# A change to a kernel

A Trainium2 kernel in Tile. Each change is traced through the code before it is run; then its result is given, and at the end why.

## The inputs

From the reference program:

~~~python
D_MODEL = 2048
BATCH = 1
SEQ = 256
DEPTH = 1
MIX_WIDTH = D_MODEL
POOL_WIDTH = MIX_WIDTH // 2
POOL_WINDOWS = (2, 4, 8, 16)
POOL_GROUP = POOL_WIDTH // len(POOL_WINDOWS)
ATTN_WIDTH = MIX_WIDTH - POOL_WIDTH
HEAD_DIM = 128
N_HEADS = ATTN_WIDTH // HEAD_DIM
DILATED_PATTERNS = ((128, 1), (512, 4), (2048, 16))
MAX_WINDOW = max(w for w, _ in DILATED_PATTERNS)
Q_BLOCK = 128
IN_WIDTH = POOL_WIDTH + 3 * ATTN_WIDTH
D_FF = 4 * D_MODEL
NORM_EPS = 1e-6
N_MEM = 256
D_MIX = D_MODEL
D_DELTA = D_MIX // 2
D_CONV = D_MIX - D_DELTA
DN_HEADS = 8
DN_HEAD_DIM = D_DELTA // DN_HEADS
DN_CONV_W = 4
DN_CHUNK = 64
CF_CONV_W = 31
XA_HEADS = 4
XA_HEAD_DIM = D_MODEL // XA_HEADS
D_FF_2 = 4 * D_MODEL
EPS = 1e-6
D_IN = 4 * D_DELTA + 2 * DN_HEADS + 2 * D_CONV
_drawn_inputs = setup_inputs
def setup_inputs(seed=0):
    out = dict(first_inputs(seed))
    for name, value in second_inputs(seed + 1).items():
        if name != "x":
            out[name + "_2"] = value
    return out
def setup_inputs(seed=0):
    import zlib
    import numpy as np
    out = dict(_drawn_inputs(seed))
    spreads = {}
    factors = {'norm_mix_g_2': 3.596,
     'dn_norm_g_2': 8.0,
     'cf_dw_b_2': 3.221,
     'cf_ln_g_2': 20.3,
     'cf_ln_b_2': 23.556,
     'norm_xa_g_2': 8.0,
     'norm_mem_g_2': 8.0,
     'norm_mlp_g_2': 12.62,
     'norm_final_g_2': 22.649}
    for name, (base, spread) in spreads.items():
        noise = np.random.default_rng([zlib.crc32(name.encode()), seed]).standard_normal(out[name].shape)
        drawn = base * np.exp(spread * noise) if base else spread * noise
        out[name] = __import__('jax').numpy.asarray(drawn.astype(out[name].dtype))
    for name, factor in factors.items():
        out[name] = (out[name] * factor).astype(out[name].dtype)
    return out
~~~

## The kernel

This version passes the check below. Parts that the changes do not touch are left out, as marked.

~~~python
import math
from contextlib import ExitStack
import numpy as np
import concourse.bacc as bacc
import concourse.bass as bass
import concourse.tile as tile
from concourse import mybir
from concourse.bass_utils import run_bass_kernel_spmd
F32 = mybir.dt.float32
F32R = mybir.dt.float32r
I32 = mybir.dt.int32
AF = mybir.ActivationFunctionType
ALU = mybir.AluOpType
AX = mybir.AxisListType
D = 2048
T = 256
KT = D // 128
EPS = 1e-6
HEADS = 8
WINDOWS = (2, 4, 8, 16)
# ... lines 21 to 26 stand in the diff
    ("g_fin", 16), ("g_mix2", 16), ("g_dn", 1), ("cf_b", 8), ("ln_g", 8), ("ln_b", 8),
    ("g_xa", 16), ("g_mem", 16), ("g_mlp2", 16), ("g_fin2", 16),
    ("dn_w", 96), ("cf_w", 248), ("a_log", 8), ("dt_bias", 8),
# ... lines 30 to 36 left out
CON_COLS = [
    ("ident", 128), ("dist", 384), ("logc", 384), ("tri", 128), ("mid", 128),
    ("after", 128), ("causal", 128), ("winv", 16),
# ... lines 40 to 46 left out
def shape_constants():
    p = np.arange(128)
    c = np.zeros((128, NCON), np.float32)
    def put(name, v):
        o, w = CON_OFF[name]
        c[:, o:o + w] = v
# ... lines 53 to 66 left out
def build(ctx, tc, a):
    nc = tc.nc
    PSUM = bass.MemoryType.PSUM
    cp = ctx.enter_context(tc.tile_pool(name="cp", bufs=1))
    wp = ctx.enter_context(tc.tile_pool(name="wp", bufs=3))
    p2 = ctx.enter_context(tc.tile_pool(name="p2", bufs=50))
    tp = ctx.enter_context(tc.tile_pool(name="tp", bufs=3))
    mm = ctx.enter_context(tc.tile_pool(name="mm", bufs=4, space=PSUM))
    sm = ctx.enter_context(tc.tile_pool(name="sm", bufs=4, space=PSUM))
    dp = ctx.enter_context(tc.tile_pool(name="dp", bufs=1, space=bass.MemoryType.DRAM))
    X = cp.tile([128, KT, T], F32, name="X")
    vec = cp.tile([128, NVEC], F32, name="vec")
    con = cp.tile([128, NCON], F32, name="con")
    ones = cp.tile([128, 1], F32, name="ones")
    avg = cp.tile([128, 128], F32, name="avg")
    def V(name, i=None, n=1):
        o, w = VEC_OFF[name]
        if i is None:
            return vec[:, o:o + w]
        return vec[:, o + i:o + i + n]
    def C(name):
        o, w = CON_OFF[name]
        return con[:, o:o + w]
    ident = C("ident")
    def big(dt=F32, name="b"):
        return p2.tile([128, 512], dt, name=name, tag="p2")
    class Packed:
        def __init__(self, n, name):
            self.t = [big(F32, name) for _ in range((n + 1) // 2)]
# ... lines 96 to 102 stand in the diff
        return tp.tile([128, w], F32, name=tag, tag=f"{tag}{w}", bufs=bufs)
    def psum(name="ps"):
        return sm.tile([128, 512], F32, name=name, tag="sm")
    def mul(out, x, y, eng=None):
        (eng or nc.vector).tensor_mul(out, x, y)
    def add(out, x, y, eng=None):
        (eng or nc.vector).tensor_add(out, x, y)
    def stt(out, x, s, y, op0, op1):
        nc.vector.scalar_tensor_tensor(out=out, in0=x, scalar=s, in1=y, op0=op0, op1=op1)
    def wload(src):
        raw = wp.tile([128, 1024], F32, name="raw", tag="raw", bufs=5)
        nc.sync.dma_start(out=raw, in_=src)
        hi = wp.tile([128, 1024], F32R, name="wH", tag="wH", bufs=3)
        nc.scalar.copy(hi, raw)
        lo = wp.tile([128, 1024], F32R, name="wL", tag="wL", bufs=3)
        nc.vector.tensor_sub(lo, raw, hi.bitcast(F32))
        return hi, lo
    def split(src, scale=None, name="a"):
        t = big(F32R, name)
        if scale is None:
            nc.scalar.copy(t[:, :256], src)
            nc.vector.tensor_sub(t[:, 256:], src, t[:, :256].bitcast(F32))
        else:
            nc.scalar.activation(t[:, :256], src, AF.Copy, scale=scale)
            stt(t[:, 256:], src, scale, t[:, :256].bitcast(F32), ALU.mult, ALU.subtract)
        return t
    def halves(ps, p=128):
        c = tmp("c")
        nc.scalar.copy(c[:p], ps[:p, 256:])
# ... lines 132 to 137 stand in the diff
            ps = {f: mm.tile([128, 512], F32, name="mm", tag="mm") for f in group}
            for kg in range(nkg):
                for f in group:
                    hi, lo = wload(W(f, kg))
                    for k in range(8):
                        x = at[kg * 8 + k]
                        first = kg == 0 and k == 0
                        last = kg == nkg - 1 and k == 7
                        w = slice(k * 128, k * 128 + 128)
                        nc.tensor.matmul(ps[f], lhsT=hi[:, w], rhs=x, start=first, stop=False)
                        nc.tensor.matmul(ps[f][:, :256], lhsT=lo[:, w], rhs=x[:, :256],
# ... lines 149 to 154 stand in the diff
            for kg in range(8):
                hi, lo = wload(W(n, kg))
                for k in range(2):
                    x = at[kg * 2 + k]
                    first = kg == 0 and k == 0
                    last = kg == 7 and k == 1
                    w = slice(k * 512, k * 512 + 512)
                    for t in range(2):
                        xh = x[:, t * 128:t * 128 + 128]
                        xl = x[:, 256 + t * 128:256 + t * 128 + 128]
# ... lines 165 to 172 stand in the diff
        nc.vector.tensor_scalar(out=ri, in0=v.bitcast(I32), scalar1=1, scalar2=None,
                                op0=ALU.logical_shift_right)
        nc.vector.tensor_scalar(out=ri, in0=ri, scalar1=-1, scalar2=RSQRT_SEED,
                                op0=ALU.mult, op1=ALU.add)
        h = tiny(w, "h")
        nc.vector.tensor_scalar(out=h, in0=v, scalar1=-0.5, scalar2=None, op0=ALU.mult)
        t = tiny(w, "t")
        for _ in range(3):
            mul(t, r, r)
            mul(t, t, h)
            stt(r, t, 1.5, r, ALU.add, ALU.mult)
        return r
    class Stat:
        def __init__(self):
            self.acc = long("acc")
            self.n = 0
        def add_sq(self, src, scale=1.0):
            if self.n == 0:
                nc.scalar.activation(self.acc, src, AF.Square, scale=scale)
            else:
                q = tmp("sq")
                nc.scalar.activation(q, src, AF.Square, scale=scale)
                add(self.acc, self.acc, q, nc.gpsimd)
            self.n += 1
        def mean(self, n, eps=EPS):
            ps = psum()
            for t in range(2):
                nc.tensor.matmul(ps[:, t:t + 1], lhsT=self.acc[:, t * 128:t * 128 + 128], rhs=ones,
                                 start=True, stop=True)
            v = tiny(2, "v")
            nc.vector.tensor_scalar(out=v, in0=ps[:, :2], scalar1=1.0 / n, scalar2=eps,
                                    op0=ALU.mult, op1=ALU.add)
            return v
        def rstd(self, n):
            return rsqrt(self.mean(n), 2)
    def bcast(r):
        ps = psum()
        for t in range(2):
            nc.tensor.matmul(ps[:, t * 128:t * 128 + 128], lhsT=r[:, t:t + 1].to_broadcast([128, 128]),
                             rhs=ident, start=True, stop=True)
        b = long("rb")
        nc.scalar.copy(b, ps[:, :256])
        return b
# ... lines 216 to 226 left out
    at = [in_stage(k, V("g_mix", k), st) for k in range(KT)]
    r1 = st.rstd(D)
    r1b = bcast(r1)
# ... lines 230 to 235 left out
    def evac_u(f, ps):
# ... lines 237 to 255 left out
        if f % 2 == 1:
            for o in range(2):
# ... lines 258 to 262 left out
                nc.scalar.activation(yp[i], po[:, :256], AF.Copy, scale=V("pool_scale", i))
                stp.add_sq(yp[i])
            dcur.clear()
    gemm_f(lambda f, kg: a["w_in_f"][f, kg], [[f] for f in range(8)], at, evac_u)
    vt = [[None, None], [None, None]]
    def evac_v(n, t, ps):
        vt[t][n] = big(F32, "v")
        nc.scalar.activation(vt[t][n], ps, AF.Copy, scale=r1[:, t:t + 1])
    gemm_t(lambda n, kg: a["w_in_t"][n, kg], range(2), at, evac_v)
    ymix = [None] * 16
    def norm_out(raw, gname, st, base):
        rb = bcast(st.rstd(1024))
        for i in range(8):
            y = tmp("t")
            stt(y, raw[i], V(gname, i), rb, ALU.mult, ALU.mult)
            ymix[base + i] = split(y)
    norm_out(yp, "g_pool", stp, 0)
# ... lines 280 to 285 stand in the diff
        stt(t, C("dist"), -SLOPES[h], C("logc"), ALU.mult, ALU.add)
        ps = psum()
        nc.tensor.matmul(ps[:, :128], lhsT=q[:, :128], rhs=k[:, :128], start=True, stop=True)
        nc.tensor.matmul(ps[:, 128:384], lhsT=q[:, 128:], rhs=k, start=True, stop=True)
        stt(t, ps[:, :384], 128.0 ** -0.5, t, ALU.mult, ALU.add)
        m = tiny(2, "m")
        nc.vector.reduce_max(m[:, 0:1], t[:, :128], axis=AX.X)
        nc.vector.reduce_max(m[:, 1:2], t[:, 128:], axis=AX.X)
        nm = tiny(2, "nm")
        nc.vector.tensor_scalar(out=nm, in0=m, scalar1=-1.0, scalar2=None, op0=ALU.mult)
        p = big(F32, "ap")[:, :384]
        l = tiny(2, "l")
        nc.scalar.activation(p[:, :128], t[:, :128], AF.Exp, bias=nm[:, 0:1], accum_out=l[:, 0:1])
        nc.scalar.activation(p[:, 128:], t[:, 128:], AF.Exp, bias=nm[:, 1:2], accum_out=l[:, 1:2])
# ... lines 300 to 310 stand in the diff
        nc.tensor.matmul(po[:, 128:256], lhsT=vt[1][h // 4][:, c], rhs=pts[:, 256:], start=False, stop=True)
        nc.scalar.copy(ya[h], po[:, :256])
        sta.add_sq(ya[h])
    def evac_qk(f, ps):
        h, is_k = f % 8, f >= 16
        s = halves(ps)
        if not is_k:
            qk[h] = big(F32, "qk")
# ... lines 319 to 327 stand in the diff
    def residual(gain, rb=None, after=None):
        st = Stat()
        nxt = [None] * KT
        def evac(f, ps):
            s = halves(ps)
            if rb is not None:
                mul(s, s, rb)
            add(X[:, f, :], X[:, f, :], s)
            if gain is not None:
                nxt[f] = split(X[:, f, :], gain(f))
            st.add_sq(X[:, f, :])
            if after is not None:
                after(f)
        return evac, nxt, st
    ev, at, st = residual(lambda f: V("g_mlp", f))
    gemm_f(lambda f, kg: a["w_out_f"][f, kg], SPLIT4, ymix, ev)
    def mlp(w1, w2, at, st, gain, after=None):
        r = st.rstd(D)
        rr = tiny(2, "rr")
        mul(rr, r, r)
# ... lines 348 to 367 left out
    mul(gg, V("g_fin"), V("g_mix2"))
    stg = Stat()
    at, st = mlp("w_up_f", "w_down_f", at, st, lambda f: gg[:, f:f + 1],
                 lambda f: stg.add_sq(X[:, f, :], V("g_fin", f)))
    r1 = st.rstd(D)
    m2 = stg.mean(D, 0.0)
    v2 = tiny(2, "v2")
    mul(v2, r1, r1)
    mul(v2, v2, m2)
    nc.vector.tensor_scalar(out=v2, in0=v2, scalar1=EPS, scalar2=None, op0=ALU.add)
    r2 = rsqrt(v2, 2)
    mul(r2, r2, r1)
    r1b = bcast(r1)
    cb = bcast(r2)
    half_w = cp.tile([128, 345], F32, name="half_w")
    o = VEC_OFF["dn_w"][0]
    nc.vector.tensor_scalar(out=half_w[:, :344], in0=vec[:, o:o + 344], scalar1=0.5, scalar2=None,
                            op0=ALU.mult)
    nc.vector.tensor_scalar(out=half_w[:, 344:345], in0=V("g_dn"), scalar1=0.5, scalar2=None,
                            op0=ALU.mult)
# ... lines 388 to 412 stand in the diff
        return x.rearrange("p (t h) -> p t h", t=2)
    def ts(out, x, s1, s2, o0, o1=None):
        if o1 is None:
# ... lines 416 to 516 stand in the diff
            nc.tensor.matmul(sc[:, t * 256:t * 256 + 256], lhsT=kq[h][:, t * 128:t * 128 + 128],
# ... lines 518 to 526 stand in the diff
        x = tmp("xc")
        mul(x, s, cb, nc.gpsimd)
        yv = tmp("yc")
        nc.scalar.activation(yv, x, AF.Copy, scale=half_w[:, f * 4 + 3:f * 4 + 4])
        for j in range(1, 4):
            stt(yv[:, j:], x[:, :256 - j], half_w[:, f * 4 + 3 - j:f * 4 + 4 - j], yv[:, j:],
                ALU.mult, ALU.add)
        th = tmp("th")
        nc.scalar.activation(th, yv, AF.Tanh)
        if kind == 0:
            kq[h] = big(F32, "kq")
            out = kq[h][:, 256:]
# ... lines 539 to 559 stand in the diff
                nc.scalar.dma_start(
                    out=db[i, b * 4:b * 4 + 4].rearrange("u s c -> s u c"),
                    in_=MT[b].rearrange("p (u c) -> p u c", u=4)[32 * i:32 * i + 32, :, 32 * i:32 * i + 32])
        tb = wp.tile([64, 1024], F32, name="tb", tag="raw", bufs=5)
        nc.scalar.dma_start(out=tb, in_=db.rearrange("i u s c -> (i u) (s c)"))
        xb = wp.tile([64, 1024], F32, name="xb", tag="raw", bufs=5)
        nc.gpsimd.memset(xb, 0.0)
# ... lines 567 to 605 stand in the diff
                                     start=True, stop=True)
# ... lines 607 to 623 stand in the diff
                                 rhs=xt[64:128, u, 64:128], start=True, stop=True)
# ... lines 625 to 661 stand in the diff
        F = rsqrt(so, 2)
# ... lines 663 to 676 stand in the diff
        mul(x, s, cb, nc.gpsimd)
# ... lines 678 to 725 stand in the diff
    def evac_vm(n, t, ps):
# ... lines 727 to 756 stand in the diff
    sx = tiny(2, "sx")
    ts(sx, rx, 512.0 ** -0.5, None, ALU.mult)
# ... lines 759 to 764 stand in the diff
        for t in range(2):
            ps = psum()
            for j in range(4):
                nc.tensor.matmul(ps[:, :256], lhsT=qx[4 * h + j][:, t * 128:t * 128 + 128], rhs=km[4 * h + j],
                                 start=j == 0, stop=j == 3)
            m = tiny(1, "xm")
            nc.vector.reduce_max(m, ps[:, :256], axis=AX.X)
            mul(m, m, nsx[:, t:t + 1])
            l = tiny(1, "xl")
            pt_ = p[:, t * 256:t * 256 + 256]
# ... lines 775 to 780 stand in the diff
                nc.tensor.transpose(pp[:, m_ * 256 + t * 128:m_ * 256 + t * 128 + 128],
# ... lines 782 to 787 stand in the diff
                nc.tensor.matmul(po[:, :256], lhsT=vm[m_][h][:, j * 128:j * 128 + 128],
                                 rhs=pT[:, m_ * 256:m_ * 256 + 256], start=m_ == 0, stop=m_ == 1)
            xo[4 * h + j] = split(po[:, :256])
    def evac_q(f, ps):
        c = tmp("c")
        nc.scalar.copy(c, ps[:, 256:])
        if f % 2 == 0:
            qx[f] = big(F32, "qx")
            qx[f + 1] = qx[f][:, 256:]
# ... lines 797 to 804 stand in the diff
    rb = bcast(st.rstd(D))
    for f in range(16):
        o = tmp("t")
        stt(o, X[:, f, :], V("g_fin2", f), rb, ALU.mult, ALU.mult)
# ... lines 809 to 822 left out
def arrange(i):
# ... lines 824 to 839 left out
    return {
        "xT": feat(i["x"][0]),
        "memT": feat(i["mem_2"][0]).reshape(128, KT * T),
        "vec": np.ascontiguousarray(np.concatenate([parts[n] for n, _ in VEC_COLS], axis=1)),
# ... lines 844 to 850 left out
        "w_ba": np.ascontiguousarray(
            w_in2[:, 4096:4112].reshape(KT, 128, 16).transpose(1, 0, 2)).reshape(128, 256),
# ... lines 853 to 858 left out
def kernel(**inputs):
    arrays = arrange(inputs)
    nc = bacc.Bacc("TRN2", target_bir_lowering=False, num_devices=1)
# ... lines 862 to 868 stand in the diff
    o = r.results[0]["out"]
    return np.ascontiguousarray(o.transpose(1, 0, 2).reshape(D, T).T).reshape(1, T, D)
~~~

## The check

Each version is built for the chip and then run in the instruction-level simulator with its race detector on. The run must end, and the outputs must be finite and agree with the reference within bounds. A version can fail by a data race, a semaphore race, a deadlock, NaN or inf, wrong values, a read of memory that it has not written, or a refusal by the build. The simulator fills memory that was never written with NaN and refuses most reads of bytes that still belong to an earlier tile. Tile gives a tile its slot at its first write; tiles of one tag take their slots in the order in which the code first writes them, while other ready work may be reordered; a deadlock over slots is found when the kernel is built. The race detector takes semaphore waits and drains, with what follows from them, as order. Queue order serves between TensorE's matmuls and transposes, except in the row-tile case below; on another engine it does not order a compute instruction's write after an earlier compute instruction's read, whatever the distance. It also counts as data races, when nothing orders them, two engines on one PSUM bank and 32-partition quadrant, reads included; two matmuls from different row tiles of one tiling mode into one bank and quadrant; and two Pool instructions in which different Q7 cores both read or both write the same 16 partitions, the cores being counted from each operand's start partition. A wait on an engine's compute instruction covers its earlier compute instructions. Most reads of SBUF or PSUM bytes last written under another tensor's name are refused, padding included.

## Change 1, to the kernel above

~~~diff
--- before.py
+++ after.py
@@ -21,6 +21,7 @@
 PATTERNS = ((128, 1), (512, 4), (2048, 16))
 SLOPES = [2.0 ** (-8.0 * (h + 1) / HEADS) for h in range(HEADS)]
 NEG = -1.0e30
+NT = 14
 RSQRT_SEED = 0x5F3759DF
 VEC_COLS = [
     ("g_mix", 16), ("pool_scale", 8), ("g_pool", 8), ("g_attn", 8), ("g_mlp", 16),
@@ -96,7 +97,7 @@
         def __getitem__(self, i):
             return self.t[i // 2][:, (i % 2) * 256:(i % 2) * 256 + 256]
     def tmp(name="t", w=256, dt=F32):
-        return tp.tile([128, w], dt, name=name, tag="t", bufs=20)
+        return tp.tile([128, w], dt, name=name, tag="t", bufs=NT)
     def long(name):
         return tp.tile([128, 256], F32, name=name, tag="long", bufs=8)
     def tiny(w, tag="y", bufs=8):
@@ -132,6 +133,25 @@
         s = tmp("s")
         add(s[:p], ps[:p, :256], c[:p])
         return s
+    class Queue:
+        def __init__(self, width):
+            self.width, self.todo, self.active = width, [], []
+        def put(self, task):
+            self.todo.append(task)
+        def step(self):
+            while self.todo and len(self.active) < self.width:
+                self.active.append(self.todo.pop(0))
+            for g in list(self.active):
+                if next(g, STOP) is STOP:
+                    self.active.remove(g)
+        def drain(self):
+            while self.todo or self.active:
+                self.step()
+    STOP = object()
+    queues = []
+    def pump():
+        for q in queues:
+            q.step()
     def gemm_f(W, groups, at, evac):
         nkg = len(at) // 8
         for group in groups:
@@ -149,6 +169,7 @@
                                          start=False, stop=last)
             for f in group:
                 evac(f, ps[f])
+                pump()
     def gemm_t(W, ns, at, evac):
         for n in ns:
             ps = [mm.tile([128, 512], F32, name="mt", tag="mm") for _ in range(2)]
@@ -165,8 +186,11 @@
                         nc.tensor.matmul(ps[t], lhsT=xh, rhs=hi[:, w], start=first, stop=False)
                         nc.tensor.matmul(ps[t], lhsT=xh, rhs=lo[:, w], start=False, stop=False)
                         nc.tensor.matmul(ps[t], lhsT=xl, rhs=hi[:, w], start=False, stop=last)
+                if kg % 2 == 1 and kg < 7:
+                    pump()
             for t in range(2):
                 evac(n, t, ps[t])
+            pump()
     def rsqrt(v, w):
         r = tiny(w, "r")
         ri = r.bitcast(I32)
@@ -280,6 +304,8 @@
     qk = {}
     ya = Packed(8, "ya")
     sta = Stat()
+    attn_q = Queue(2)
+    queues.append(attn_q)
     def attention(h):
         q, k = qk[h][:, :256], qk[h][:, 256:]
         t = big(F32, "at")[:, :384]
@@ -300,11 +326,13 @@
         nc.vector.reciprocal(l, l)
         nc.scalar.activation(p[:, :128], p[:, :128], AF.Copy, scale=l[:, 0:1])
         nc.scalar.activation(p[:, 128:], p[:, 128:], AF.Copy, scale=l[:, 1:2])
+        yield
         pt = psum()
         for j in range(3):
             nc.tensor.transpose(pt[:, j * 128:j * 128 + 128], p[:, j * 128:j * 128 + 128], ident)
         pts = big(F32, "apt")[:, :384]
         nc.vector.tensor_copy(pts, pt[:, :384])
+        yield
         c = slice((h % 4) * 128, (h % 4) * 128 + 128)
         po = psum()
         nc.tensor.matmul(po[:, :256], lhsT=vt[0][h // 4][:, c], rhs=pts[:, :256], start=True, stop=False)
@@ -319,9 +347,10 @@
         o = 256 if is_k else 0
         mul(qk[h][:, o:o + 256], s, r1b)
         if is_k:
-            attention(h)
+            attn_q.put(attention(h))
     order = [[f] for h in range(8) for f in (8 + h, 16 + h)]
     gemm_f(lambda f, kg: a["w_in_f"][f, kg], order, at, evac_qk)
+    attn_q.drain()
     norm_out(ya, "g_attn", sta, 8)
     SPLIT4 = [[0, 1, 2, 3]] + [[f] for f in range(4, 16)]
     ALLF = [[f] for f in range(16)]
@@ -388,25 +417,6 @@
     hln = cp.tile([128, 16], F32, name="hln")
     o = VEC_OFF["ln_g"][0]
     nc.vector.tensor_scalar(out=hln, in0=vec[:, o:o + 16], scalar1=0.5, scalar2=None, op0=ALU.mult)
-    wba = tmp("wba")
-    nc.sync.dma_start(out=wba, in_=a["w_ba"])
-    wbaH = tmp("wbaH", dt=F32R)
-    nc.scalar.copy(wbaH, wba)
-    wbaL = tmp("wbaL", dt=F32R)
-    nc.vector.tensor_sub(wbaL, wba, wbaH.bitcast(F32))
-    ps = mm.tile([128, 512], F32, name="mba", tag="mm")
-    for k in range(KT):
-        w = slice(k * 16, k * 16 + 16)
-        nc.tensor.matmul(ps[:16], lhsT=wbaH[:, w], rhs=at[k], start=k == 0, stop=False)
-        nc.tensor.matmul(ps[:16, :256], lhsT=wbaL[:, w], rhs=at[k][:, :256], start=False, stop=k == KT - 1)
-    s = halves(ps, 16)
-    baT = tmp("t")
-    mul(baT[:16], s[:16], cb[:16])
-    ps = psum()
-    for t in range(2):
-        nc.tensor.transpose(ps[:, t * 16:t * 16 + 16], baT[:16, t * 128:t * 128 + 128], ident[:16, :16])
-    ba = cp.tile([128, 2, 16], F32, name="ba")
-    nc.vector.tensor_copy(ba, ps[:, :32].rearrange("p (t c) -> p t c", t=2))
     def keep(name, w=16):
         return cp.tile([128, w], F32, name=name)
     def v28(x):
@@ -416,101 +426,115 @@
             nc.vector.tensor_scalar(out=out, in0=x, scalar1=s1, scalar2=None, op0=o0)
         else:
             nc.vector.tensor_scalar(out=out, in0=x, scalar1=s1, scalar2=s2, op0=o0, op1=o1)
-    beta = keep("beta")
-    nc.scalar.activation(v28(beta), ba[:, :, 0:8], AF.Tanh, scale=0.5)
-    ts(beta, beta, 0.5, 0.5, ALU.mult, ALU.add)
-    y = keep("y")
-    for t in range(2):
-        add(y[:, t * 8:t * 8 + 8], ba[:, t, 8:16], V("dt_bias"))
-    e = keep("e")
-    nc.scalar.activation(e, y, AF.Abs)
-    nc.scalar.activation(e, e, AF.Exp, scale=-1.0)
-    z = keep("z")
-    ts(z, e, 2.0, None, ALU.add)
-    nc.vector.reciprocal(z, z)
-    mul(z, z, e)
-    z2 = keep("z2")
-    mul(z2, z, z)
-    pl = keep("pl")
-    ts(pl, z2, 1.0 / 17.0, 1.0 / 15.0, ALU.mult, ALU.add)
-    for n in (13, 11, 9, 7, 5, 3, 1):
-        mul(pl, pl, z2)
-        ts(pl, pl, 1.0 / n, None, ALU.add)
-    mul(pl, pl, z)
-    ts(y, y, 0.0, None, ALU.max)
-    stt(y, pl, 2.0, y, ALU.mult, ALU.add)
-    ea = keep("ea", 8)
-    nc.scalar.activation(ea, V("a_log"), AF.Exp)
-    gl = keep("gl")
-    for t in range(2):
-        stt(gl[:, t * 8:t * 8 + 8], y[:, t * 8:t * 8 + 8], -1.0, ea, ALU.mult, ALU.mult)
-    ps = psum()
-    nc.tensor.matmul(ps[:, 0:16], lhsT=C("mid"), rhs=gl, start=True, stop=True)
-    nc.tensor.matmul(ps[:, 16:32], lhsT=C("tri"), rhs=gl, start=True, stop=True)
-    nc.tensor.matmul(ps[:, 32:48], lhsT=C("after"), rhs=gl, start=True, stop=True)
-    gmid = keep("gmid")
-    nc.vector.tensor_copy(gmid, ps[:, 0:16])
-    eg = keep("eg", 32)
-    nc.scalar.activation(eg, ps[:, 16:48], AF.Exp)
+    wba = tmp("wba")
+    nc.sync.dma_start(out=wba, in_=a["w_ba"])
+    wb = big(F32R, "wb").rearrange("p (k c) -> p k c", k=KT)
+    w3 = wba.rearrange("p (k c) -> p k c", k=KT)
+    nc.scalar.copy(wb[:, :, 0:16], w3)
+    nc.vector.tensor_sub(wb[:, :, 16:32], w3, wb[:, :, 0:16].bitcast(F32))
+    ps = mm.tile([128, 512], F32, name="mba", tag="mm")
+    for k in range(KT):
+        nc.tensor.matmul(ps[:16], lhsT=wb[:, k, 0:16], rhs=at[k], start=k == 0, stop=False)
+        nc.tensor.matmul(ps[:16, :256], lhsT=wb[:, k, 16:32], rhs=at[k][:, :256], start=False,
+                         stop=k == KT - 1)
+    s = halves(ps, 16)
+    baT = tmp("t")
+    mul(baT[:16], s[:16], cb[:16])
+    beta, gmid, eg = keep("beta"), keep("gmid"), keep("eg", 32)
     Dt = [big(F32, "Dt") for _ in range(4)]
-    for b in range(4):
+    def gates():
         ps = psum()
-        for j in range(4):
-            u = b * 4 + j
-            nc.tensor.matmul(ps[:, j * 128:j * 128 + 128],
-                             lhsT=gmid[:, u:u + 1].to_broadcast([128, 128]), rhs=ident,
-                             start=True, stop=True)
-        for j in range(4):
-            u = b * 4 + j
-            c = slice(j * 128, j * 128 + 128)
-            stt(Dt[b][:, c], ps[:, c], gmid[:, u:u + 1], C("causal"), ALU.subtract, ALU.add)
-        nc.scalar.activation(Dt[b], Dt[b], AF.Exp)
-    kq = {}
-    vT = Packed(8, "vT")
-    vtok = {}
-    rqk = keep("rqk", 32)
+        for t in range(2):
+            nc.tensor.transpose(ps[:, t * 16:t * 16 + 16], baT[:16, t * 128:t * 128 + 128], ident[:16, :16])
+        ba = keep("ba", 32)
+        nc.vector.tensor_copy(ba, ps[:, :32])
+        b3 = ba.rearrange("p (t c) -> p t c", t=2)
+        nc.scalar.activation(v28(beta), b3[:, :, 0:8], AF.Tanh, scale=0.5)
+        ts(beta, beta, 0.5, 0.5, ALU.mult, ALU.add)
+        y, e, z, z2, pl, gl = (keep(n) for n in ("y", "e", "z", "z2", "pl", "gl"))
+        for t in range(2):
+            add(y[:, t * 8:t * 8 + 8], b3[:, t, 8:16], V("dt_bias"))
+        nc.scalar.activation(e, y, AF.Abs)
+        nc.scalar.activation(e, e, AF.Exp, scale=-1.0)
+        ts(z, e, 2.0, None, ALU.add)
+        nc.vector.reciprocal(z, z)
+        mul(z, z, e)
+        mul(z2, z, z)
+        ts(pl, z2, 1.0 / 17.0, 1.0 / 15.0, ALU.mult, ALU.add)
+        for n in (13, 11, 9, 7, 5, 3, 1):
+            mul(pl, pl, z2)
+            ts(pl, pl, 1.0 / n, None, ALU.add)
+        mul(pl, pl, z)
+        ts(y, y, 0.0, None, ALU.max)
+        stt(y, pl, 2.0, y, ALU.mult, ALU.add)
+        ea = keep("ea", 8)
+        nc.scalar.activation(ea, V("a_log"), AF.Exp)
+        for t in range(2):
+            stt(gl[:, t * 8:t * 8 + 8], y[:, t * 8:t * 8 + 8], -1.0, ea, ALU.mult, ALU.mult)
+        yield
+        ps = psum()
+        nc.tensor.matmul(ps[:, 0:16], lhsT=C("mid"), rhs=gl, start=True, stop=True)
+        nc.tensor.matmul(ps[:, 16:32], lhsT=C("tri"), rhs=gl, start=True, stop=True)
+        nc.tensor.matmul(ps[:, 32:48], lhsT=C("after"), rhs=gl, start=True, stop=True)
+        nc.vector.tensor_copy(gmid, ps[:, 0:16])
+        nc.scalar.activation(eg, ps[:, 16:48], AF.Exp)
+        for b in range(4):
+            yield
+            ps = psum()
+            for j in range(4):
+                u = b * 4 + j
+                nc.tensor.matmul(ps[:, j * 128:j * 128 + 128],
+                                 lhsT=gmid[:, u:u + 1].to_broadcast([128, 128]), rhs=ident,
+                                 start=True, stop=True)
+            for j in range(4):
+                u = b * 4 + j
+                c = slice(j * 128, j * 128 + 128)
+                stt(Dt[b][:, c], ps[:, c], gmid[:, u:u + 1], C("causal"), ALU.subtract, ALU.add)
+            nc.scalar.activation(Dt[b], Dt[b], AF.Exp)
+    delta_q = Queue(3)
+    queues.append(delta_q)
+    delta_q.put(gates())
+    def rescale():
+        for f in range(16):
+            stt(X[:, f, :], X[:, f, :], V("g_fin", f), r1b, ALU.mult, ALU.mult)
+            if f % 2:
+                yield
+    kq, vT = {}, {}
     MT = [big(F32, "MT") for _ in range(4)]
     AT = [big(F32, "AT") for _ in range(4)]
     kd = [big(F32, "kd") for _ in range(2)]
-    bk = keep("bk")
-    bk2 = keep("bk2")
-    nk = keep("nk")
-    kds = keep("kds", 8)
     vtk = [big(F32, "vtk") for _ in range(4)]
+    hs = [keep(f"hs{h}") for h in range(8)]
     def U(tiles, u):
         return tiles[u // 4][:, (u % 4) * 128:(u % 4) * 128 + 128]
     def unit(h, t):
         return t * 8 + h
     def prep(h):
+        pv = psum()
+        for t in range(2):
+            nc.tensor.transpose(pv[:, t * 128:t * 128 + 128], vT[h][:, t * 128:t * 128 + 128], ident)
         ps = psum()
-        for j in range(2):
-            for t in range(2):
-                nc.tensor.transpose(ps[:, j * 256 + t * 128:j * 256 + t * 128 + 128],
-                                    kq[h][:, j * 256 + t * 128:j * 256 + t * 128 + 128], ident)
+        for j in range(4):
+            nc.tensor.transpose(ps[:, j * 128:j * 128 + 128], kq[h][:, j * 128:j * 128 + 128], ident)
         ss = tiny(4, "ss")
-        for j in range(2):
-            for t in range(2):
-                q = tmp("sqt", 128)
-                nc.scalar.activation(q, ps[:, j * 256 + t * 128:j * 256 + t * 128 + 128], AF.Square,
-                                     accum_out=ss[:, j * 2 + t:j * 2 + t + 1])
+        for j in range(4):
+            q = tmp("sqt", 128)
+            nc.scalar.activation(q, ps[:, j * 128:j * 128 + 128], AF.Square, accum_out=ss[:, j:j + 1])
         ts(ss, ss, EPS, None, ALU.add)
         r = rsqrt(ss, 4)
-        nc.vector.tensor_copy(rqk.rearrange("p (j t h) -> p j t h", j=2, t=2)[:, :, :, h],
-                              r.rearrange("p (j t) -> p j t", j=2))
-        rk = r[:, 0:2]
-        hb = v28(beta)[:, :, h]
-        hbk, hbk2, hnk = v28(bk)[:, :, h], v28(bk2)[:, :, h], v28(nk)[:, :, h]
-        mul(hbk, hb, rk)
-        mul(hbk2, hbk, rk)
-        mul(hnk, ss[:, 0:2], rk)
-        mul(kds[:, h:h + 1], rk[:, 0:1], eg[:, 16 + h:17 + h])
-        nc.scalar.activation(U(kd, h), ps[:, 0:128], AF.Copy, scale=kds[:, h:h + 1])
-        pv = psum()
-        for t in range(2):
-            nc.tensor.transpose(pv[:, t * 128:t * 128 + 128], vT[h][:, t * 128:t * 128 + 128], ident)
-        for t in range(2):
-            u = unit(h, t)
-            nc.scalar.activation(U(vtk, u), pv[:, t * 128:t * 128 + 128], AF.Copy, scale=nk[:, u:u + 1])
+        H = hs[h]
+        nc.vector.tensor_copy(H[:, 0:4], r)
+        mul(H[:, 4:6], v28(beta)[:, :, h], r[:, 0:2])
+        mul(H[:, 6:8], H[:, 4:6], r[:, 0:2])
+        mul(H[:, 8:10], ss[:, 0:2], r[:, 0:2])
+        mul(H[:, 10:11], r[:, 0:1], eg[:, 16 + h:17 + h])
+        ts(H[:, 11:12], eg[:, 8 + h:9 + h], -1.0, None, ALU.mult)
+        ts(H[:, 12:14], r[:, 2:4], 128.0 ** -0.5, None, ALU.mult)
+        nc.scalar.activation(U(kd, h), ps[:, 0:128], AF.Copy, scale=H[:, 10:11])
+        for t in range(2):
+            nc.scalar.activation(U(vtk, unit(h, t)), pv[:, t * 128:t * 128 + 128], AF.Copy,
+                                 scale=H[:, 8 + t:9 + t])
+        yield
         sc = psum()
         view = kq[h].rearrange("p (j c) -> p j c", j=2)
         for t in range(2):
@@ -518,9 +542,8 @@
                              rhs=view[:, :, t * 128:t * 128 + 128], start=True, stop=True)
         for t in range(2):
             u = unit(h, t)
-            stt(U(MT, u), sc[:, t * 256:t * 256 + 128], bk2[:, u:u + 1], U(Dt, u), ALU.mult, ALU.mult)
-            stt(U(AT, u), sc[:, t * 256 + 128:t * 256 + 256], rqk[:, u:u + 1], U(Dt, u),
-                ALU.mult, ALU.mult)
+            stt(U(MT, u), sc[:, t * 256:t * 256 + 128], H[:, 6 + t:7 + t], U(Dt, u), ALU.mult, ALU.mult)
+            stt(U(AT, u), sc[:, t * 256 + 128:t * 256 + 256], H[:, t:t + 1], U(Dt, u), ALU.mult, ALU.mult)
     def evac_qkv(f, ps):
         kind, h = f // 8, f % 8
         s = halves(ps)
@@ -539,21 +562,19 @@
         elif kind == 1:
             out = kq[h][:, :256]
         else:
-            out = vT[h]
+            out = vT[h] = tp.tile([128, 256], F32, name="vT", tag="vT", bufs=3)
         stt(out, th, 1.0, yv, ALU.add, ALU.mult)
         if kind == 2:
-            prep(h)
+            delta_q.put(prep(h))
     gemm_f(lambda f, kg: a["w_qkvz_f"][f, kg], [[j * 8 + h] for h in range(8) for j in range(3)],
            at, evac_qkv)
-    for f in range(16):
-        stt(X[:, f, :], X[:, f, :], V("g_fin", f), r1b, ALU.mult, ALU.mult)
-    XA = [big(F32, "XA") for _ in range(4)]
+    XA = [big(F32, "XA") for _ in range(2)]
     XB = [big(F32, "XB") for _ in range(4)]
-    uu = [big(F32, "uu") for _ in range(4)]
+    ymix = [None] * 16
+    zs = Packed(8, "zs")
     def invert():
-        for i in range(4):
-            nc.gpsimd.memset(XA[i], 0.0)
-            nc.gpsimd.memset(XB[i], 0.0)
+        for x in XB:
+            nc.gpsimd.memset(x, 0.0)
         db = dp.tile([4, 16, 32, 32], F32, name="db")
         for i in range(4):
             for b in range(4):
@@ -567,39 +588,46 @@
         nc.gpsimd.memset(xb[:, 0:1024:33], 1.0)
         t3 = tb.rearrange("p (s c) -> p s c", s=32)
         x3 = xb.rearrange("p (c s) -> p c s", c=32)
+        yield
         for j in range(31):
             n = 31 - j
-            w = tp.tile([64, 256], F32, name="fs", tag="t", bufs=20)
+            w = tp.tile([64, 256], F32, name="fs", tag="t", bufs=NT)
             w3 = w[:, :n * (j + 1)].rearrange("p (i s) -> p i s", i=n)
             mul(w3, t3[:, j, j + 1:32].unsqueeze(2).to_broadcast([64, n, j + 1]),
                 x3[:, j, 0:j + 1].unsqueeze(1).to_broadcast([64, n, j + 1]))
             nc.vector.tensor_sub(x3[:, j + 1:32, 0:j + 1], x3[:, j + 1:32, 0:j + 1], w3)
+            if j % 8 == 7:
+                yield
         dx = dp.tile([4, 16, 32, 32], F32, name="dx")
         nc.scalar.dma_start(out=dx.rearrange("i u c s -> (i u) (c s)"), in_=xb)
+        xav = [x.rearrange("p (u s) -> p u s", u=8) for x in XA]
+        xbv = [x.rearrange("p (u s) -> p u s", u=4) for x in XB]
         for i in range(4):
+            o = (i % 2) * 32
+            for b in range(2):
+                nc.scalar.dma_start(out=xav[b][32 * i:32 * i + 32, :, o:o + 32],
+                                    in_=dx[i, b * 8:b * 8 + 8].rearrange("u c s -> c u s"))
+        for i in range(4):
+            o = (i % 2) * 32
             for b in range(4):
-                nc.scalar.dma_start(
-                    out=XA[b].rearrange("p (u s) -> p u s", u=4)[32 * i:32 * i + 32, :, 32 * i:32 * i + 32],
-                    in_=dx[i, b * 4:b * 4 + 4].rearrange("u c s -> c u s"))
+                nc.vector.transpose(xbv[b][32 * i:32 * i + 32, :, 32 * i:32 * i + 32],
+                                    xav[b // 2][32 * i:32 * i + 32, (b % 2) * 4:(b % 2) * 4 + 4, o:o + 32])
+        yield
         for b in range(4):
-            nc.vector.transpose(XB[b], XA[b])
-        for b in range(4):
-            v = lambda t: t.rearrange("p (u c) -> p u c", u=4)
-            mt, xa, xt = v(MT[b]), v(XA[b]), v(XB[b])
-            lo_, hi_ = (0, 64), (32, 96)
+            mt, xt = MT[b].rearrange("p (u c) -> p u c", u=4), xbv[b]
+            xa = xav[b // 2][:, (b % 2) * 4:(b % 2) * 4 + 4, :]
+            pairs = ((0, 32), (64, 96))
             p1 = psum()
-            for k in range(2):
-                l, g = lo_[k], hi_[k]
+            for l, g in pairs:
                 for u in range(4):
                     nc.tensor.matmul(p1[g:g + 32, u * 32:u * 32 + 32], lhsT=mt[l:l + 32, u, g:g + 32],
-                                     rhs=xa[l:l + 32, u, l:l + 32], start=True, stop=True)
+                                     rhs=xa[l:l + 32, u, 0:32], start=True, stop=True)
             P = tmp("ip")
-            for k in range(2):
-                g = hi_[k]
+            for l, g in pairs:
                 nc.scalar.copy(P[g:g + 32, :128], p1[g:g + 32, :128])
+            yield
             p2_ = psum()
-            for k in range(2):
-                l, g = lo_[k], hi_[k]
+            for l, g in pairs:
                 for u in range(4):
                     c = slice(u * 32, u * 32 + 32)
                     nc.tensor.matmul(p2_[g:g + 32, c], lhsT=xt[g:g + 32, u, g:g + 32], rhs=P[g:g + 32, c],
@@ -607,17 +635,18 @@
                     c2 = slice(128 + u * 32, 128 + u * 32 + 32)
                     nc.tensor.matmul(p2_[l:l + 32, c2], lhsT=P[g:g + 32, c], rhs=xt[g:g + 32, u, g:g + 32],
                                      start=True, stop=True)
-            for k in range(2):
-                l, g = lo_[k], hi_[k]
-                pv = p2_.rearrange("p (x u c) -> p x u c", x=4, u=4)
-                ts(xa[g:g + 32, :, l:l + 32], pv[g:g + 32, 0], -1.0, None, ALU.mult)
+            pv = p2_.rearrange("p (x u c) -> p x u c", x=4, u=4)
+            for l, g in pairs:
+                ts(xa[g:g + 32, :, 0:32], pv[g:g + 32, 0], -1.0, None, ALU.mult)
                 ts(xt[l:l + 32, :, g:g + 32], pv[l:l + 32, 1], -1.0, None, ALU.mult)
+            yield
             p3 = psum()
             for u in range(4):
                 nc.tensor.matmul(p3[64:128, u * 64:u * 64 + 64], lhsT=mt[0:64, u, 64:128],
                                  rhs=xa[0:64, u, 0:64], start=True, stop=True)
             P = tmp("ip")
             nc.scalar.copy(P[64:128], p3[64:128, :256])
+            yield
             p4 = psum()
             for u in range(4):
                 nc.tensor.matmul(p4[0:64, u * 64:u * 64 + 64], lhsT=P[64:128, u * 64:u * 64 + 64],
@@ -625,37 +654,38 @@
             ts(xt[0:64, :, 64:128], p4[0:64, :256].rearrange("p (u c) -> p u c", u=4), -1.0, None, ALU.mult)
     def chain(h):
         u0, u1 = unit(h, 0), unit(h, 1)
+        H = hs[h]
         ps = psum()
         nc.tensor.matmul(ps[:, :128], lhsT=U(XB, u0), rhs=U(vtk, u0), start=True, stop=True)
-        ts(U(uu, u0), ps[:, :128], bk[:, u0:u0 + 1], None, ALU.mult)
+        W = big(F32, "W")
+        U0, S, ot = W[:, 0:128], W[:, 128:256], W[:, 256:512]
+        R, U1 = U0, S
+        nc.scalar.activation(U0, ps[:, :128], AF.Copy, scale=H[:, 4:5])
+        yield
         s1 = psum()
-        nc.tensor.matmul(s1[:, :128], lhsT=U(kd, h), rhs=U(uu, u0), start=True, stop=True)
-        S = tmp("S", 128)
-        nc.scalar.copy(S, s1[:, :128])
-        o = psum()
-        nc.tensor.matmul(o[:, :128], lhsT=U(AT, u0), rhs=U(uu, u0), start=True, stop=True)
+        nc.tensor.matmul(s1[:, :128], lhsT=U(kd, h), rhs=U0, start=True, stop=True)
+        nc.tensor.matmul(s1[:, 128:256], lhsT=U(AT, u0), rhs=U0, start=True, stop=True)
+        nc.vector.tensor_copy(S, s1[:, :128])
+        nc.scalar.copy(ot[:, :128], s1[:, 128:256])
+        yield
         zq = psum()
         nc.tensor.matmul(zq[:, :128], lhsT=kq[h][:, 128:256], rhs=S, start=True, stop=True)
         nc.tensor.matmul(zq[:, 128:256], lhsT=kq[h][:, 384:512], rhs=S, start=True, stop=True)
-        neg = tiny(1, "neg")
-        ts(neg, eg[:, u1:u1 + 1], -1.0, None, ALU.mult)
-        R = tmp("R", 128)
-        stt(R, zq[:, :128], neg, U(vtk, u1), ALU.mult, ALU.add)
-        oq = tmp("oq", 128)
-        nc.scalar.activation(oq, zq[:, 128:256], AF.Copy, scale=eg[:, u1:u1 + 1])
+        stt(R, zq[:, :128], H[:, 11:12], U(vtk, u1), ALU.mult, ALU.add)
+        nc.scalar.activation(ot[:, 128:], zq[:, 128:256], AF.Copy, scale=eg[:, u1:u1 + 1])
+        yield
         ps = psum()
         nc.tensor.matmul(ps[:, :128], lhsT=U(XB, u1), rhs=R, start=True, stop=True)
-        ts(U(uu, u1), ps[:, :128], bk[:, u1:u1 + 1], None, ALU.mult)
-        nc.tensor.matmul(o[:, 128:256], lhsT=U(AT, u1), rhs=U(uu, u1), start=True, stop=True)
-        ot = tmp("ot", 256)
-        nc.scalar.copy(ot[:, :128], o[:, :128])
-        add(ot[:, 128:], o[:, 128:256], oq)
+        nc.scalar.activation(U1, ps[:, :128], AF.Copy, scale=H[:, 5:6])
+        yield
+        o = psum()
+        nc.tensor.matmul(o[:, :128], lhsT=U(AT, u1), rhs=U1, start=True, stop=True)
+        add(ot[:, 128:], o[:, :128], ot[:, 128:])
         so = tiny(2, "so")
         for t in range(2):
             q = tmp("sqt", 128)
             nc.scalar.activation(q, ot[:, t * 128:t * 128 + 128], AF.Square, accum_out=so[:, t:t + 1])
-        rq = tiny(2, "rq")
-        ts(rq, rqk.rearrange("p (j t h) -> p j t h", j=2, t=2)[:, 1, :, h], 128.0 ** -0.5, None, ALU.mult)
+        rq = H[:, 12:14]
         mul(so, so, rq)
         mul(so, so, rq)
         ts(so, so, 1.0 / 128.0, EPS, ALU.mult, ALU.add)
@@ -663,14 +693,13 @@
         mul(F, F, rq)
         for t in range(2):
             ts(ot[:, t * 128:t * 128 + 128], ot[:, t * 128:t * 128 + 128], F[:, t:t + 1], None, ALU.mult)
+        yield
         pt = psum()
         for t in range(2):
             nc.tensor.transpose(pt[:, t * 128:t * 128 + 128], ot[:, t * 128:t * 128 + 128], ident)
         yo = tmp("t")
         stt(yo, pt[:, :256], half_w[:, 344:345], zs[h], ALU.mult, ALU.mult)
         ymix[h] = split(yo)
-    ymix = [None] * 16
-    zs = Packed(8, "zs")
     def evac_z(f, ps):
         s = halves(ps)
         x = tmp("xc")
@@ -678,48 +707,99 @@
         th = tmp("th")
         nc.scalar.activation(th, x, AF.Tanh, scale=0.5)
         stt(zs[f - 24], th, 1.0, x, ALU.add, ALU.mult)
-    invert()
+    delta_q.drain()
+    delta_q.width = 1
+    delta_q.put(invert())
     gemm_f(lambda f, kg: a["w_qkvz_f"][f, kg], [[f] for f in range(24, 32)], at, evac_z)
-    for h in range(8):
-        chain(h)
-    cy = Packed(8, "cy")
-    cc = {}
+    gemm_at = at
+    cy, cin = Packed(8, "cy"), Packed(8, "cin")
     lsum = long("lsum")
-    def conv(i, x):
-        yv = cy[i]
-        w = lambda j: half_w[:, 96 + i * 31 + j:96 + i * 31 + j + 1]
-        nc.scalar.activation(yv, x, AF.Identity, scale=w(30), bias=V("cf_b", i))
-        for sft in range(1, 31):
-            stt(yv[:, sft:], x[:, :256 - sft], w(30 - sft), yv[:, sft:], ALU.mult, ALU.add)
+    stl = Stat()
+    conv_q = Queue(1)
+    queues.append(conv_q)
+    def conv(i):
+        x, y = cin[i], cy[i]
+        w = lambda j: half_w[:, 96 + i * 31 + 30 - j:96 + i * 31 + 30 - j + 1]
+        nc.scalar.activation(y, x, AF.Identity, scale=w(0), bias=V("cf_b", i))
+        z = tp.tile([128, 256], F32, name="cz", tag="cz", bufs=2)
+        nc.gpsimd.memset(z[:, :1], 0.0)
+        nc.scalar.activation(z[:, 1:], x[:, :255], AF.Copy, scale=w(1))
+        k = 2
+        for step in range(10):
+            if step < 9:
+                p = tmp("cp")
+                nc.scalar.activation(p[:, k:], x[:, :256 - k], AF.Copy, scale=w(k))
+                add(z[:, k:], z[:, k:], p[:, k:], nc.gpsimd)
+                k += 1
+            for _ in range(2):
+                stt(y[:, k:], x[:, :256 - k], w(k), y[:, k:], ALU.mult, ALU.add)
+                k += 1
+            if step % 2:
+                yield
+        assert k == 31
+        add(y, y, z)
         if i == 0:
-            nc.gpsimd.tensor_copy(lsum, yv)
+            nc.gpsimd.tensor_copy(lsum, y)
         else:
-            add(lsum, lsum, yv, nc.gpsimd)
+            add(lsum, lsum, y, nc.gpsimd)
+    def layer_norm():
+        ps = psum()
+        nc.tensor.matmul(ps[:, :256], lhsT=avg, rhs=lsum, start=True, stop=True)
+        mu = long("mu")
+        nc.scalar.copy(mu, ps[:, :256])
+        for i in range(8):
+            nc.vector.tensor_sub(cy[i], cy[i], mu)
+            stl.add_sq(cy[i])
+            if i % 2:
+                yield
+        yield
+        lb = bcast(stl.rstd(1024))
+        for i in range(8):
+            yv = tmp("yc")
+            mul(yv, cy[i], lb)
+            w = tmp("xc")
+            nc.scalar.activation(w, yv, AF.Identity, scale=hln[:, i:i + 1], bias=hln[:, 8 + i:9 + i])
+            th = tmp("th")
+            nc.scalar.activation(th, w, AF.Tanh)
+            q = tmp("t")
+            stt(q, th, 1.0, w, ALU.add, ALU.mult)
+            ymix[8 + i] = split(q)
+            if i % 2:
+                yield
     def evac_glu(f, ps):
         i = f % 8
         s = halves(ps)
         if f < 8:
-            x = tmp("xg")
-            mul(x, s, cb)
-            cc[i] = x
+            mul(cin[i], s, cb)
             return
         x = tmp("xc")
         mul(x, s, cb, nc.gpsimd)
         th = tmp("th")
         nc.scalar.activation(th, x, AF.Tanh, scale=0.5)
-        c = tmp("cin")
-        stt(c, th, 1.0, cc[i], ALU.add, ALU.mult)
-        conv(i, c)
+        stt(cin[i], th, 1.0, cin[i], ALU.add, ALU.mult)
+        conv_q.put(conv(i))
+    mt = [None] * 16
+    stm = Stat()
+    def mem_prep():
+        for c in range(4):
+            raw = wp.tile([128, 1024], F32, name="raw", tag="raw", bufs=5)
+            nc.sync.dma_start(out=raw, in_=a["memT"][:, c * 1024:c * 1024 + 1024])
+            for j in range(4):
+                src = raw[:, j * 256:j * 256 + 256]
+                mt[c * 4 + j] = split(src, V("g_mem", c * 4 + j))
+                stm.add_sq(src)
+                if j % 2:
+                    yield
+    delta_q.drain()
+    delta_q.width = 4
+    for h in range(8):
+        delta_q.put(chain(h))
+    conv_q.put(rescale())
+    delta_q.put(mem_prep())
     gemm_f(lambda f, kg: a["w_glu_f"][f, kg], [[f] for i in range(8) for f in (i, 8 + i)], at, evac_glu)
-    mt = []
-    stm = Stat()
-    for c in range(4):
-        raw = wp.tile([128, 1024], F32, name="raw", tag="raw", bufs=5)
-        nc.sync.dma_start(out=raw, in_=a["memT"][:, c * 1024:c * 1024 + 1024])
-        for j in range(4):
-            src = raw[:, j * 256:j * 256 + 256]
-            mt.append(split(src, V("g_mem", c * 4 + j)))
-            stm.add_sq(src)
+    delta_q.drain()
+    conv_q.put(layer_norm())
+    conv_q.width = 2
     rm = stm.rstd(D)
     rmb = bcast(rm)
     vm = [[None] * 4 for _ in range(2)]
@@ -727,30 +807,12 @@
         vm[t][n] = big(F32, "vm")
         nc.scalar.activation(vm[t][n], ps, AF.Copy, scale=rm[:, t:t + 1])
     gemm_t(lambda n, kg: a["xa_wv_t"][n, kg], range(4), mt, evac_vm)
-    ps = psum()
-    nc.tensor.matmul(ps[:, :256], lhsT=avg, rhs=lsum, start=True, stop=True)
-    mu = long("mu")
-    nc.scalar.copy(mu, ps[:, :256])
-    stl = Stat()
-    for i in range(8):
-        nc.vector.tensor_sub(cy[i], cy[i], mu)
-        stl.add_sq(cy[i])
-    lb = bcast(stl.rstd(1024))
-    for i in range(8):
-        yv = tmp("yc")
-        mul(yv, cy[i], lb)
-        w = tmp("xc")
-        nc.scalar.activation(w, yv, AF.Identity, scale=hln[:, i:i + 1], bias=hln[:, 8 + i:9 + i])
-        th = tmp("th")
-        nc.scalar.activation(th, w, AF.Tanh)
-        q = tmp("t")
-        stt(q, th, 1.0, w, ALU.add, ALU.mult)
-        ymix[8 + i] = split(q)
     km = Packed(16, "km")
     def evac_km(f, ps):
         s = halves(ps)
         mul(km[f], s, rmb)
     gemm_f(lambda f, kg: a["xa_wk_f"][f, kg], ALLF, mt, evac_km)
+    conv_q.drain()
     ev, at, st = residual(lambda f: V("g_xa", f))
     gemm_f(lambda f, kg: a["w_out2_f"][f, kg], SPLIT4, ymix, ev)
     rx = st.rstd(D)
@@ -759,6 +821,8 @@
     nsx = tiny(2, "nsx")
     ts(nsx, sx, -1.0, None, ALU.mult)
     qx = {}
+    xa_q = Queue(2)
+    queues.append(xa_q)
     xo = [None] * 16
     def xattn(h):
         p = big(F32, "xp")
@@ -775,6 +839,7 @@
             nc.scalar.activation(pt_, ps[:, :256], AF.Exp, scale=sx[:, t:t + 1], bias=m, accum_out=l)
             nc.vector.reciprocal(l, l)
             ts(pt_, pt_, l, None, ALU.mult)
+            yield
         pp = psum()
         for t in range(2):
             for m_ in range(2):
@@ -782,6 +847,7 @@
                                     p[:, t * 256 + m_ * 128:t * 256 + m_ * 128 + 128], ident)
         pT = big(F32, "xpT")
         nc.vector.tensor_copy(pT, pp)
+        yield
         for j in range(4):
             po = psum()
             for m_ in range(2):
@@ -797,8 +863,9 @@
             qx[f] = qx[f][:, :256]
         add(qx[f], ps[:, :256], c)
         if f % 4 == 3:
-            xattn(f // 4)
+            xa_q.put(xattn(f // 4))
     gemm_f(lambda f, kg: a["xa_wq_f"][f, kg], ALLF, at, evac_q)
+    xa_q.drain()
     ev, at, st = residual(lambda f: V("g_mlp2", f))
     gemm_f(lambda f, kg: a["xa_wo_f"][f, kg], SPLIT4, xo, ev)
     _, st = mlp("mlp1_f", "mlp2_f", at, st, None)
@@ -862,7 +929,7 @@
     aps = {n: nc.dram_tensor(n, v.shape, mybir.dt.from_np(v.dtype), kind="ExternalInput").ap()
            for n, v in arrays.items()}
     aps["out"] = nc.dram_tensor("out", (128, KT, T), F32, kind="ExternalOutput").ap()
-    with tile.TileContext(nc) as tc:
+    with tile.TileContext(nc, schedule_with_timeline_sim=True) as tc:
         with ExitStack() as ctx:
             build(ctx, tc, aps)
     r = run_bass_kernel_spmd(nc, [arrays], core_ids=[0])
~~~

### Trace

1. Hunks, in order.
- `NT = 14`: tag "t" drops from 20 slots to 14.
- `Queue`/`pump`: generators are advanced after each `evac` and inside `gemm_t`; this changes program order only.
- `attention` and `xattn` gain yields and are drained before their consumers.
- `wbaH`/`wbaL` become one p2 tile `wb`; the gate arithmetic moves into `gates()`; `baT` (tag "t") is read later.
- `prep` writes `hs[h]`; `vT` moves to tag "vT", bufs=3.
- `invert`: `XA` shrinks to 2 tiles, loses its memset, gets per-block DVE transposes; `uu` is removed.
- `chain` uses one tile `W`; `conv` is split over ACT, Pool and DVE (tag "cz"); `cin` is new; `rescale`, `mem_prep` and `layer_norm` are queued.
- `schedule_with_timeline_sim=True` is added.

2. Does "t" with 14 slots deadlock? `baT` is read at the first pump, after `evac_qkv(0)`. That evac takes c, s, xc, yc, th, so 5 slots. `P = tmp("ip")` lives across one yield, with an `evac_z` of 4 tiles between. No tile lives across 14 allocations. All `psum()` tiles in `gates`, `prep`, `chain` and `invert` are consumed before their yield.

3. `prep` against `gates`. There is one pump per f. `gates` runs the gate arithmetic at pump 1, `eg` at pump 2 and `Dt[0..3]` at pumps 3 to 6. `prep(0)` is put in the third evac, so its first part runs at pump 3, after `eg`. Its second part runs at pump 4.

4. At pump 4 the active list is [gates, prep(0)], so `gates` writes `Dt[1]` first. `prep(0)` then reads `U(Dt, u)` for u = 0 and u = 8. `U` indexes `tiles[u // 4]`, so u = 8 is `Dt[2]`, columns 0:128. A recount of the generator: pump 1 runs to the first `yield`. Pump 2 runs the three matmuls and `eg`, then enters `for b` and stops at `yield` with b = 0. Pump 3 writes `Dt[0]`, pump 4 `Dt[1]`, pump 5 `Dt[2]`, pump 6 `Dt[3]`.

5. The order of groups is `[[j * 8 + h] for h in range(8) for j in range(3)]`, giving f = 0, 8, 16, 1, and so on. `evac_qkv(16)` has kind 2 and puts `prep(0)`; the `pump()` right after it is pump 3. Width is 3, so `prep(0)` joins at once and runs to its single `yield`. At pump 4, after f = 1, it issues `stt(U(MT, u), sc[...], H[:, 6 + t:7 + t], U(Dt, u), ...)` with t = 1, u = 8. In program order no instruction has written `Dt[2]` yet; its first write comes one pump later. Dependencies follow the traced order, so the read has no producer and the pump-5 write is ordered after it. `Dt = [big(...)]` only declares the tile. The read meets bytes of a slot never written under that name. The same holds for the `AT` line. The removed block wrote all four `Dt` tiles before the gemm, and that order is gone. This fault does not depend on the schedule. `prep(1)` reads units 1 and 9 at pump 7, after `Dt[2]` exists, so only head 0 is hit.

6. How it shows. The p2 pool has cycled many times by this point (`at`, `qk`, `ymix`, MLP splits), so any slot holds an earlier tile's bytes, and the simulator refuses that read. A tile gets its slot at its first write, and here a read precedes it. How the builder treats that order, the Trainium skill does not say; a build refusal or a wait cycle is possible but not shown by any printed line.

7. Is `XA` read where unwritten? The DMAs fill partitions 32i:32i+32, columns o:o+32 with o = (i % 2)·32 of each 64-column unit. Partitions 0:32 and 64:96 get columns 0:32; partitions 32:64 and 96:128 get 32:64. The transposes read those same blocks. `p1` reads `xa[l:l + 32, u, 0:32]` for l = 0 and 64, both written. `ts(xa[g:g + 32, :, 0:32], ...)` fills partitions 32:64 and 96:128. `p3` reads `xa[0:64, u, 0:64]`, which includes partitions 0:32, columns 32:64. No DMA, `ts` or memset writes that block, because the `nc.gpsimd.memset(XA[i], 0.0)` was removed. This is a second unwritten read, certain, and later than step 5. The product needs zeros there.

8. Row tiles in `invert`: `p1` takes l = 0 into partitions 32:64 and l = 64 into 96:128, different quadrants. `p2_` takes row g into quadrants g and l, so each quadrant has a single row tile. This matches the structure before the change.

9. `chain` aliases. `R` is `U0` and is written after both matmuls that read `U0`; `U1` is `S` and is written after the `zq` matmuls. Tile tracks these write-after-read edges. `s1` and `zq` are read by DVE and ACT in one bank; Tile serialises same-bank pairs of two engines within a tensor. `H` columns 0 to 13 are all written in `prep` before use.

10. `conv`. `z` takes taps 1, 2, 5, ..., 26; `y` takes tap 0 and the pairs 3-4 up to 27-28, then 29-30 at step 9, so k ends at 31. `w(j)` uses index 30 − j, the same as the old `w(30 - sft)`. `z[:, :1]` is memset and `z[:, 1:]` written by ACT. `p[:, k:]` is read only where written.

11. `layer_norm` against the convolutions. At width 1, `rescale` takes 9 pumps and each `conv` 6, so the 16 GLU pumps finish `rescale`, `conv(0)` and one step of `conv(1)`. At width 2 the rest run in pairs. `conv(1)` has 5 pumps left, `conv(2)` 6; then `conv(3)` starts one pump before `conv(4)`, and likewise 5 before 6. `conv(7)` starts when `conv(5)` ends, and `layer_norm` starts when `conv(6)` ends, one pump later. `conv(7)` then has about 5 pumps left, so the mean matmul reads `lsum` without channel group 7, and `cy[7]` is centred mid-convolution. This gives wrong values, later than steps 5 and 7.

12. p2 pressure. During the GLU gemm the live tiles are `at` 16, `kq` 8, `AT` 4, `kd` 2, `vtk` 4, `XB` 4, `zs` 4, `cy` and `cin` up to 8, which makes 50 at the extreme. `W`, `ymix` and `mt` come on top as `kq`, `XB`, `AT` and `zs` free. The first four chains end by pump 6 and free 4 `kq` while adding 4 `ymix`; at pumps 7 to 12 four `W` are live. `mem_prep` starts near pump 13, after about 18 slots have freed. The count is tight but stays within 50. SBUF: "t" gives up 6 KiB, and "vT" and "cz" add 5 KiB.

13. Weighing. The first certain fault is the read of `Dt[2]` by `prep(0)` at pump 4, before `gates` writes it. The unwritten `XA` block read by `p3` follows and is of the same kind. The early `layer_norm` would give wrong values only after both. A build-time refusal or a p2 deadlock could come earlier but is not established. The forecast is a refused read of unwritten memory.

Verdict before the run: it reads memory that it has not written, or goes out of bounds (chance of passing: 2 in 100).

### Result

The version read memory that it had not written, or went out of bounds.

~~~text
RuntimeError: Attempt to read data for sbuf tensor Dt_9931 (id: 1788) accessed memory that's potentially conflicting with
  - h_7024 (line 93, 
~~~

## Trying a fix

Step 5 found it: Dt_9931 (id 1788) is read without its write, on bytes of h_7024 (line 93); the message is cut there. Repair: `Dt[2]` second, keeping the yields. Step 7 needs zeros in `XA`, step 11 a wait for the last `conv`; both are mended.

~~~diff
--- before.py
+++ after.py
@@ -479,5 +479,5 @@
         nc.vector.tensor_copy(gmid, ps[:, 0:16])
         nc.scalar.activation(eg, ps[:, 16:48], AF.Exp)
-        for b in range(4):
+        for b in (0, 2, 1, 3):
             yield
             ps = psum()
@@ -574,5 +574,5 @@
     zs = Packed(8, "zs")
     def invert():
-        for x in XB:
+        for x in XA + XB:
             nc.gpsimd.memset(x, 0.0)
         db = dp.tile([4, 16, 32, 32], F32, name="db")
@@ -744,4 +744,6 @@
             add(lsum, lsum, y, nc.gpsimd)
     def layer_norm():
+        while len(conv_q.active) > 1:
+            yield
         ps = psum()
         nc.tensor.matmul(ps[:, :256], lhsT=avg, rhs=lsum, start=True, stop=True)
~~~

`gates` precedes `prep(0)` in the active list, so `Dt[2]` is written at pump 4 before its read; `prep(1)` needs the same pair. The memset covers the block `p3` reads; `XA` slots come earlier, about 48 of 50 live. The wait starts the mean when `conv(7)` ends, at pump 23 of 32; p2 then peaks near 49. Another hidden fault is the main risk; a pass is likely. Chance of passing: 77 in 100.

The patched version passed the check.

The run confirms the three edits together; the patched version was not run on a chip. None was tested alone, so the need for the `XA` and `layer_norm` edits rests on reading. The patch cures the fault and keeps the yields in `gates()`. It gives up the overlap of `layer_norm` with `conv(7)`, which the mean over all eight groups does not allow, and restores the removed memset of all of `XA`; zeroing partitions 0:32, columns 32:64 of each unit would do. The p2 counts are estimates.

## Why change 1 failed

The deciding rule is the check's: most reads of SBUF or PSUM bytes last written under another tensor's name are refused, and this read was. Before the change, the kernel wrote all four `Dt` tiles before the gemm, so every `prep` had its producers earlier in program order.

By the code a chip would be harmed: stale bytes multiply into unit 8 of `MT` and `AT`, and nothing recomputes them (not run).

The trace in hindsight. Steps 4 and 5 decided it: the pump count puts `Dt[2]` one pump after its first read. Step 3 had the same schedule. The message names the tile without its index; that it is `Dt[2]` comes from this count.

Step 6's doubt is settled: the build accepted the kernel and the simulator refused the read. Step 13's doubt over a p2 deadlock is settled too: the build found none, in the failing version or in the patched version.

The second faults, the unzeroed `XA` block (step 7) and the early `layer_norm` (step 11), were not reached in the failing run. Both hold on a recount, and the patched version has neither; no run showed either of them.

To carry over. When straight-line code is cut into generators advanced by a shared pump, number the pumps and check, for each consumer, that every tile index it computes (here `u // 4` with `u = t * 8 + h`) has been written at an earlier point in program order.
